# A change to a kernel

A Trainium2 kernel in Tile. Each change is traced through the code before it is run; then its result is given, and at the end why.

## The inputs

From the reference program:

~~~python
D_MODEL = 1024
BATCH = 1
SEQ = 1024
DEPTH = 2
PLE_DIM = 256
N_EVEN = (DEPTH + 1) // 2
N_ODD = DEPTH // 2
S5_WIDTH = D_MODEL // 2
S5_GROUP = 16
S5_GROUPS = S5_WIDTH // S5_GROUP
S5_STATE = 64
SB_HEAD_DIM = 64
SB_HEADS = (D_MODEL // 2) // SB_HEAD_DIM
SB_WIDTH = SB_HEADS * SB_HEAD_DIM
MIX_WIDTH = S5_WIDTH + SB_WIDTH
IN_WIDTH = S5_WIDTH + 3 * SB_WIDTH
Q_BLOCK = 128
POOL_WINDOWS = (2, 4, 8, 16)
POOL_GROUP = D_MODEL // len(POOL_WINDOWS)
D_FF = 4 * D_MODEL
EPS = 1e-6
DT_MIN = 1e-3
DT_MAX = 1e-1
kernel_name = "hybrid_s5_stickbreak_pool_trunk"
_first_inputs = setup_inputs
_narrow_inputs = setup_inputs
~~~

The reference program's inputs, by name, type and shape:

~~~text
x: float32 [1, 1024, 1024]
p: float32 [2, 1, 1024, 256]
ln_mix_even: float32 [1, 1024]
w_in_even: float32 [1, 1024, 2048]
s5_lambda_re: float32 [1, 32, 64]
s5_lambda_im: float32 [1, 32, 64]
s5_log_dt: float32 [1, 32]
s5_b_re: float32 [1, 32, 64, 16]
s5_b_im: float32 [1, 32, 64, 16]
s5_c_re: float32 [1, 32, 16, 64]
s5_c_im: float32 [1, 32, 16, 64]
s5_d: float32 [1, 512]
s5_w_glu: float32 [1, 512, 512]
sb_q_gain: float32 [1, 64]
sb_k_gain: float32 [1, 64]
w_out_even: float32 [1, 1024, 1024]
ln_mix_odd: float32 [1, 1024]
pool_w: float32 [1, 4, 256, 256]
pool_scale: float32 [1, 1024]
ln_mlp: float32 [2, 1024]
w_mlp_up: float32 [2, 1024, 4096]
w_mlp_down: float32 [2, 4096, 1024]
ln_ple: float32 [2, 1024]
w_ple_gate: float32 [2, 1024, 1024]
w_ple_up: float32 [2, 256, 1024]
~~~

## The kernel

This version passes the check below. Parts that the changes do not touch are left out, as marked.

~~~python
import math
from contextlib import ExitStack
import numpy as np
import concourse.bass as bass
import concourse.tile as tile
from concourse import mybir
from concourse.masks import make_identity
F32 = mybir.dt.float32
F32R = mybir.dt.float32r
BF16 = mybir.dt.bfloat16
I32 = mybir.dt.int32
AF = mybir.ActivationFunctionType
ALU = mybir.AluOpType
PSUM = bass.MemoryType.PSUM
P = 128
SEQ = 1024
HT = 512
# ... lines 18 to 25 left out
CST, CST_N = {}, 0
for _n, _w in (("ident", 128), ("sel", 32), ("selT", 128), ("mask", 128), ("corr", 64)):
# ... lines 28 to 30 left out
G_EVEN, G_ODD, G_POOL, G_MLP, G_PLE = 0, 8, 16, (24, 32), (40, 48)
class Kern:
    def __init__(self, ctx, tc, A):
# ... lines 34 to 40 stand in the diff
        if bufs is None:
            bufs = self.bufs.get(tag, 1)
# ... lines 43 to 48 stand in the diff
    def const(self, shape, name, dt=F32):
        return self.sb.tile(shape, dt, tag="c_" + name, name=name, bufs=1)
    def consts(self):
        nc, A, v = self.nc, self.A, self.nc.vector
# ... lines 53 to 55 left out
        self.ident, self.sel, self.selT = cut["ident"], cut["sel"], cut["selT"]
# ... lines 57 to 63 left out
        v.tensor_copy(out=self.identb, in_=cut["ident"])
        v.tensor_copy(out=self.maskb, in_=cut["mask"])
        self.qg = self.const([P, 2], "qg")
# ... lines 67 to 73 stand in the diff
        ap = b[0][0:shape[0], b[1]:b[1] + n]
        b[1] += n
        if dt != F32:
            ap = ap.bitcast(dt)
        if len(shape) > 2:
            names = "abcd"[:len(shape) - 1]
            ap = ap.rearrange(f"p ({' '.join(names)}) -> p {' '.join(names)}", **dict(zip(names, shape[1:])))
# ... lines 81 to 85 left out
    def exp_small(self, x, out):
# ... lines 87 to 91 left out
        v.tensor_scalar(out=k, in0=r, scalar1=1.0 / math.log(2.0), scalar2=MAGIC, op0=ALU.mult, op1=ALU.add)
        v.tensor_single_scalar(out=k, in_=k, scalar=-MAGIC, op=ALU.add)
        v.scalar_tensor_tensor(out=r, in0=k, scalar=-LN2_HI, in1=r, op0=ALU.mult, op1=ALU.add)
        v.scalar_tensor_tensor(out=r, in0=k, scalar=-LN2_LO, in1=r, op0=ALU.mult, op1=ALU.add)
        v.tensor_single_scalar(out=q, in_=r, scalar=1.0 / 5040, op=ALU.mult)
        for c in (720, 120, 24, 6, 2, 1):
            v.scalar_tensor_tensor(out=q, in0=q, scalar=1.0 / c, in1=r, op0=ALU.add, op1=ALU.mult)
        v.scalar_tensor_tensor(out=q, in0=q, scalar=1.0, in1=m, op0=ALU.add, op1=ALU.mult)
        v.tensor_single_scalar(out=k, in_=k, scalar=127.0, op=ALU.add)
# ... lines 101 to 103 left out
    def sincos_small(self, x, s, c):
        v = self.nc.vector
        k, r, r2, ps, pc, m, m1 = (self.s5_small(f"sc{i}") for i in range(7))
        ki = self.s5_small("sci").bitcast(I32)
        kj = self.s5_small("scj").bitcast(I32)
        v.tensor_scalar(out=k, in0=x, scalar1=2.0 / math.pi, scalar2=MAGIC, op0=ALU.mult, op1=ALU.add)
        v.tensor_single_scalar(out=k, in_=k, scalar=-MAGIC, op=ALU.add)
        for i, p in enumerate((PIO2_1, PIO2_2, PIO2_3)):
            v.scalar_tensor_tensor(out=r, in0=k, scalar=-p, in1=x if i == 0 else r, op0=ALU.mult, op1=ALU.add)
        v.tensor_tensor(out=r2, in0=r, in1=r, op=ALU.mult)
        v.tensor_single_scalar(out=ps, in_=r2, scalar=1.0 / 362880, op=ALU.mult)
        for a in (-1.0 / 5040, 1.0 / 120, -1.0 / 6):
            v.scalar_tensor_tensor(out=ps, in0=ps, scalar=a, in1=r2, op0=ALU.add, op1=ALU.mult)
        v.scalar_tensor_tensor(out=ps, in0=ps, scalar=1.0, in1=r, op0=ALU.add, op1=ALU.mult)
        v.tensor_single_scalar(out=pc, in_=r2, scalar=-1.0 / 3628800, op=ALU.mult)
        for a in (1.0 / 40320, -1.0 / 720, 1.0 / 24, -0.5):
            v.scalar_tensor_tensor(out=pc, in0=pc, scalar=a, in1=r2, op0=ALU.add, op1=ALU.mult)
        v.tensor_single_scalar(out=pc, in_=pc, scalar=1.0, op=ALU.add)
# ... lines 122 to 124 left out
        v.tensor_scalar(out=m1, in0=m, scalar1=-1.0, scalar2=1.0, op0=ALU.mult, op1=ALU.add)
# ... lines 126 to 137 left out
    def s5_params(self):
        nc, A = self.nc, self.A
# ... lines 140 to 152 left out
        S = self.s5_small
# ... lines 154 to 159 left out
        AR2 = self.s5t([P, 16, 2, 9])
        AI2 = self.s5t([P, 16, 2, 9])
# ... lines 162 to 179 left out
        v.tensor_tensor(out=fi, in0=t0, in1=t1, op=ALU.subtract)
# ... lines 181 to 183 left out
        for n in (1, 2, 4):
            br_ = AR[:, :, n:n + 1].to_broadcast([P, 16, n])
            bi_ = AI[:, :, n:n + 1].to_broadcast([P, 16, n])
            xr, xi = AR[:, :, 1:n + 1], AI[:, :, 1:n + 1]
            yr, yi = AR[:, :, n + 1:2 * n + 1], AI[:, :, n + 1:2 * n + 1]
            tt = tp[:, :, 0:n]
            mu(yr, xr, br_)
            mu(tt, xi, bi_)
            v.tensor_tensor(out=yr, in0=yr, in1=tt, op=ALU.subtract)
            mu(yi, xr, bi_)
            mu(tt, xi, br_)
            v.tensor_tensor(out=yi, in0=yi, in1=tt, op=ALU.add)
        g.tensor_copy(out=AR2[:, :, 1, :], in_=AR)
        g.tensor_copy(out=AI2[:, :, 1, :], in_=AI)
        self.mag8 = S("mag8")
# ... lines 199 to 203 left out
        for lv in range(9):
            yr, yi = S(f"rr{lv}"), S(f"ri{lv}")
            mu(yr, xr, xr)
            mu(t0, xi, xi)
            v.tensor_tensor(out=yr, in0=yr, in1=t0, op=ALU.subtract)
            v.scalar_tensor_tensor(out=yi, in0=xr, scalar=2.0, in1=xi, op0=ALU.mult, op1=ALU.mult)
            if lv >= 2:
                mu(t0, yr, yr)
                mu(t1, yi, yi)
                v.tensor_tensor(out=t0, in0=t0, in1=t1, op=ALU.add)
                v.tensor_scalar(out=t0, in0=t0, scalar1=-0.5, scalar2=1.5, op0=ALU.mult, op1=ALU.add)
                mu(yr, yr, t0)
                mu(yi, yi, t0)
                self.rot.append((yr, yi))
            xr, xi = yr, yi
        B2 = self.s5t([P, 16, 2, 16])
        tb = self.t([P, 16, 16], "t2", name="tb")
        fr_ = fr.unsqueeze(2).to_broadcast([P, 16, 16])
        fi_ = fi.unsqueeze(2).to_broadcast([P, 16, 16])
        mu(B2[:, :, 0, :], bre, fr_)
        mu(tb, bim, fi_)
        v.tensor_tensor(out=B2[:, :, 0, :], in0=B2[:, :, 0, :], in1=tb, op=ALU.subtract)
        mu(B2[:, :, 1, :], bim, fr_)
        mu(tb, bre, fi_)
        v.tensor_tensor(out=B2[:, :, 1, :], in0=B2[:, :, 1, :], in1=tb, op=ALU.add)
        self.AR2, self.AI2, self.B2 = AR2, AI2, B2
        self.turned = [self.s5t([P, 4, 2, 16]) for _ in range(3)]
        self.cmask = self.s5t([P, P])
        g.memset(self.cmask, 1.0)
# ... lines 233 to 239 stand in the diff
        ms = slice(4 * gt, 4 * gt + 4)
        for lv in range(7):
            n = 1 << lv
            er, ei = (x[:, ms].unsqueeze(2).to_broadcast([P, 4, n]) for x in self.rot[lv])
            xr, xi = co[:, :, 0:n], si[:, :, 0:n]
            yr, yi = co[:, :, n:2 * n], si[:, :, n:2 * n]
            tt = self.t([P, 2, 4, 64], "t2", name="tt")
            ta, tb = tt[:, 0, :, 0:n], tt[:, 1, :, 0:n]
            g.tensor_tensor(out=yr, in0=xr, in1=er, op=ALU.mult)
            g.tensor_tensor(out=ta, in0=xi, in1=ei, op=ALU.mult)
            g.tensor_tensor(out=yi, in0=xr, in1=ei, op=ALU.mult)
            g.tensor_tensor(out=tb, in0=xi, in1=er, op=ALU.mult)
# ... lines 252 to 261 stand in the diff
        neg = lambda o, i: g.tensor_single_scalar(out=o, in_=i, scalar=-1.0, op=ALU.mult)
        g.tensor_copy(out=BS[:, :, 1, :], in_=B2[:, :, 0, :])
        neg(BS[:, :, 0, :], B2[:, :, 1, :])
        g.tensor_copy(out=C2[:, :, 0, :], in_=cre)
# ... lines 266 to 285 stand in the diff
                    nc.tensor.matmul(pk[0:16, m], self.B2[rows, 4 * gt + m, ri, :],
                                     ca[rows, 2 * m + ri].rearrange("p j h -> p (j h)"),
                                     start=(ri == 0), stop=(ri == 1))
            nc.scalar.copy(out=kt[:, g2::2], in_=pk[0:16])
        k0 = kt[:, :, 0:16]
        dI = self.t([16, 8, 16], "t2", name="dI")
# ... lines 292 to 343 stand in the diff
        S = []
        for ri in range(2):
            a, b = t("ra"), t("rb")
            tt(v, a, V[ri], co, ALU.mult)
            tt(v, b, V[1 - ri], si, ALU.mult)
            tt(v, a, a, b, ALU.add if ri == 0 else ALU.subtract)
# ... lines 350 to 366 stand in the diff
                nc.tensor.matmul(py[:, m], U[:, gl], M[:, gl], start=True, stop=False)
                for ri in range(2):
                    nc.tensor.matmul(py[:, m], X[rows, ri, m, :],
                                     ca[rows, 2 * m + ri].rearrange("p j h -> p (j h)"),
# ... lines 371 to 381 stand in the diff
            nc.scalar.copy(out=hi, in_=src)
        else:
# ... lines 384 to 393 stand in the diff
        raw = self.t([P, 1024], tags[0], name="wr")
        hi, lo = (self.t([P, 1024], tags[1], F32R, name="w") for _ in range(2))
        self.nc.sync.dma_start(out=raw, in_=src)
        self.split(raw, hi, lo, hi_eng, self.wlo)
        return tuple(t.rearrange("p (k n) -> p k n", k=K) for t in (hi, lo))
    def gemm(self, ps, w, m, x):
        K = len(x)
        cs = slice(m * P, (m + 1) * P)
        for k in range(K):
            (wh, wl), (xh, xl) = (w[0][:, k, cs], w[1][:, k, cs]), x[k]
            for i, (a, b) in enumerate(((wh, xh), (wl, xh), (wh, xl))):
                self.nc.tensor.matmul(ps, a, b, start=(k == 0 and i == 0), stop=(k == K - 1 and i == 2))
    def gemm_wide(self, ps, w, x):
        for k in range(8):
            xh, xl = x[k]
            for i in range(3):
                for p, (wh, wl) in zip(ps, w):
                    a, b = ((wh, xh), (wl, xh), (wh, xl))[i]
                    self.nc.tensor.matmul(p, a[:, k], b, start=(k == 0 and i == 0), stop=(k == 7 and i == 2))
    def norm_add(self, hf, x, add_eng):
        nc = self.nc
        if self.acc[hf] is None:
            self.acc[hf] = self.t([P, HT], "t2", name="acc")
            nc.scalar.activation(out=self.acc[hf], in_=x, func=AF.Square)
        else:
            sq = self.t([P, HT], "t2", name="sq")
            nc.scalar.activation(out=sq, in_=x, func=AF.Square)
            e = nc.vector if add_eng == "v" else nc.gpsimd
            e.tensor_tensor(out=self.acc[hf], in0=self.acc[hf], in1=sq, op=ALU.add)
    def rsqrt(self, ps, n, out):
        nc, v = self.nc, self.nc.vector
        a = self.t([P, HT], "t2", name="ra")
        nc.scalar.activation(out=a, in_=ps, func=AF.Ln, bias=self.eps, scale=1.0 / n)
        nc.scalar.activation(out=out, in_=a, func=AF.Exp, scale=-0.5)
        nc.scalar.activation(out=a, in_=out, func=AF.Square)
        v.scalar_tensor_tensor(out=a, in0=ps, scalar=n * EPS, in1=a, op0=ALU.add, op1=ALU.mult)
# ... lines 430 to 436 stand in the diff
    def order(self, ins, after):
        if after is not None:
            self.tc.add_manual_dep(ins.ins, after.ins.name, mybir.DependencyInfo(
                mybir.DependencyClass.NoSync, mybir.DependencyReason.DATA), reason="order")
    def gained(self, x, gcol, hi, lo):
# ... lines 442 to 450 stand in the diff
        x = []
        for k in range(0, 8, 2):
            t = self.u([P, 2, HT], "x")
            self.order(self.nc.sync.dma_start(out=t, in_=self.A["x"][hf][:, k:k + 2, :]), after)
            x += [t[:, 0, :], t[:, 1, :]]
        return x
    def proj_u(self):
# ... lines 458 to 461 left out
        x = [[self.u([P, 2, HT], "x") for _ in range(4)] for hf in range(2)]
        load = lambda hf, k: nc.sync.dma_start(out=x[hf][k], in_=self.A["x"][hf][:, 2 * k:2 * k + 2, :])
        w = []
        for k in range(4):
            load(0, k)
            if k < 2:
                w.append(self.wload(self.A["w_in"][k], 8))
            for i in range(2):
                self.final(0, 2 * k + i, x[0][k][:, i, :], G_EVEN, "g")
        for j in (2, 3):
            w.append(self.wload(self.A["w_in"][j], 8))
# ... lines 473 to 479 stand in the diff
        for j in range(4):
            self.put_u(0, j, ps[j])
        for k in range(8):
            self.final(1, k, x[1][k // 2][:, k % 2, :], G_EVEN)
        for j in range(4):
            ps = self.p([P, HT], "mm")
            self.gemm(ps, w[j], 0, self.xg[1])
# ... lines 487 to 500 stand in the diff
                                     in0=sp(ps), in1=sp(self.r[hf]), op=ALU.mult)
    def qk_dst(self, which, hf, j):
        return (self.k if which else self.q)[hf][j // 2][:, j % 2, :]
# ... lines 504 to 510 stand in the diff
        nc.scalar.activation(out=sq, in_=d, func=AF.Square)
        nc.tensor.matmul(self.st[32 * j:32 * j + 32], self.sel, sq, start=True, stop=True)
        if j == 3:
# ... lines 514 to 520 stand in the diff
    def put_v(self, hf, j, ps):
# ... lines 522 to 548 stand in the diff
                    if last:
                        nc.tensor.matmul(pz[:, b1 - b0 - P:b1 - b0], self.identb, self.maskb, start=False, stop=True)
                    nc.scalar.copy(out=zs[:, n * N + b0:n * N + b1], in_=pz[:, 0:b1 - b0])
            v.tensor_single_scalar(out=na.bitcast(I32), in_=zs.bitcast(I32), scalar=-2147483648, op=ALU.bitwise_or)
            v.tensor_single_scalar(out=rz, in_=zs, scalar=0.0, op=ALU.max)
            nc.scalar.activation(out=na, in_=na, func=AF.Exp)
            nc.scalar.activation(out=na, in_=na, func=AF.Ln, bias=1.0)
# ... lines 556 to 576 stand in the diff
                    nc.scalar.copy(out=wT[:, k0 * P:k1 * P], in_=pt[:, 0:(k1 - k0) * P])
                else:
                    v.tensor_copy(out=wT[:, k0 * P:k1 * P], in_=pt[:, 0:(k1 - k0) * P])
            for n, o in enumerate(hs):
                head = 2 * pair + o
                for kb in range(nk):
                    self.last_pe = nc.tensor.matmul(self.avp[64 * o:64 * o + 64, i * P:(i + 1) * P],
                                                    self.v[kb // 2][:, kb % 2, head * 64:head * 64 + 64],
# ... lines 585 to 594 stand in the diff
                yield
            if n >= ahead:
                back(units[n - ahead])
                yield
    def glu(self):
        nc = self.nc
        with self.tc.high_priority():
            for k in range(4):
                self.last_act = nc.scalar.activation(out=self.Y[k], in_=self.Y[k], func=AF.Gelu_apprx_tanh)
                self.order(self.last_act, self.last_y)
            self.preload()
        yield
        w = [self.wload(self.A["w_glu"][i], 4) for i in range(2)]
        sp = lambda x: x.rearrange("p (t c) -> p t c", t=8)
        z = [self.u([P, 8, P], "z") for _ in range(4)]
        for hf in range(2):
            cs = slice(64 * hf, 64 * hf + 64)
            Yp = self.act(4, "Yp")
            for k in range(4):
                self.split(self.Y[k][:, :, cs], *(sp(x) for x in Yp[k]))
            for m in range(4):
                ps = self.p([P, HT], "mm")
                self.gemm(ps, w[m // 2], m % 2, Yp)
                copied = nc.scalar.copy(out=z[m][:, :, cs], in_=sp(ps))
                yield
        with self.tc.high_priority():
            for m in range(4):
                self.last_act = nc.scalar.activation(out=z[m], in_=z[m], func=AF.Sigmoid)
                self.order(self.last_act, copied)
            self.preload()
# ... lines 625 to 653 stand in the diff
                if self.r[hf] is None:
                    self.norm_end(hf)
                hi, lo = hid[hf][m]
                t = self.t([P, HT], "t2", name="relu")
                v.scalar_tensor_tensor(out=t, in0=ps, scalar=0.0, in1=self.r[hf], op0=ALU.max, op1=ALU.mult)
# ... lines 659 to 664 stand in the diff
            for m in range(8):
                ps = self.p([P, HT], "mm")
                self.gemm(ps, dn[m // 2], m % 2, hid[hf])
                v.tensor_tensor(out=h[hf][m], in0=h[hf][m], in1=ps, op=ALU.add)
                if f == 7:
                    self.final(hf, m, h[hf][m], G_PLE[i])
                yield
            if f == 7:
                self.r[hf] = None
    def ple_setup(self, i, hf):
        raw = self.t([P, 2, HT], "wr", name="pt")
        self.nc.sync.dma_start(out=raw, in_=self.A["p"][i, hf])
        hi, lo = self.u([P, 2, HT], "pth", F32R), self.u([P, 2, HT], "ptl", F32R)
        self.split(raw, hi, lo)
        return [(hi[:, k, :], lo[:, k, :]) for k in range(2)]
    def ple(self, i, halves, h):
        nc, v = self.nc, self.nc.vector
        pt = {hf: self.ple_setup(i, hf) for hf in halves}
        x = {hf: self.xg[hf] for hf in halves}
        for n in range(2):
            wu = self.wload(self.A["w_pu"][i, n], 2)
            for m in range(4):
                w = self.wload(self.A["w_gate"][i, 4 * n + m], 8)
                for hf in halves:
                    hk = h[hf][4 * n + m]
                    ps = self.p([P, HT], "mm")
                    self.gemm(ps, w, 0, x[hf])
# ... lines 692 to 698 stand in the diff
                    self.last_act = nc.scalar.activation(out=sg, in_=sg, func=AF.Sigmoid)
                    v.tensor_tensor(out=sg, in0=sg, in1=pu, op=ALU.mult)
                    v.tensor_tensor(out=hk, in0=hk, in1=sg, op=ALU.add)
# ... lines 702 to 708 stand in the diff
    def pool(self, hf, h):
        nc, v = self.nc, self.nc.vector
        xg = self.xg[hf]
        self.preload()
        for m in range(8):
            gi = m // 2
            w = 2 << gi
            ps = self.p([P, HT], "mm")
            if m % 4 == 0:
                pw = self.wload(self.A["pool_w"][m // 4], 4)
            wt = [t[:, 2 * (gi % 2):2 * (gi % 2) + 2] for t in pw]
            self.gemm(ps, wt, m % 2, xg[2 * gi:2 * gi + 2])
            if m == 0:
                self.norm_end(hf)
            z = self.t([P, 16 + HT], "t2", name="pz")
            if hf == 0:
                nc.gpsimd.memset(z[:, 0:16], 0.0)
            else:
                nc.scalar.copy(out=z[:, 0:16], in_=self.halo[:, m, :])
            v.tensor_tensor(out=z[:, 16:], in0=ps, in1=self.r[hf], op=ALU.mult)
            if hf == 0:
                nc.scalar.copy(out=self.halo[:, m, :], in_=z[:, HT:])
            cur, d = z, 1
            for lv in range(gi + 1):
                nx = self.t([P, 16 + HT], "t2", name="win")
                v.tensor_tensor(out=nx[:, 2 * d - 1:], in0=cur[:, 2 * d - 1:], in1=cur[:, d - 1:16 + HT - d], op=ALU.add)
# ... lines 735 to 737 left out
            v.scalar_tensor_tensor(out=cur[:, 16:], in0=cur[:, 16:], scalar=1.0 / w, in1=z[:, 16:],
                                   op0=ALU.mult, op1=ALU.subtract)
            v.scalar_tensor_tensor(out=h[m], in0=cur[:, 16:], scalar=self.gain[:, G_POOL + m:G_POOL + m + 1], in1=h[m],
                                   op0=ALU.mult, op1=ALU.add)
            self.final(hf, m, h[m], G_MLP[1])
            yield
        self.r[hf] = None
    def preload(self):
        load = lambda: self.nc.scalar.preload_act_table_set("natural_log_exp_and_others")
        if self.last_act is None:
            return load()
        with self.tc.issue_after(self.last_act.ins):
            load()
    def build(self):
        nc, v = self.nc, self.nc.vector
        self.acc, self.av, self.pair_end, self.last_act = {}, {}, {}, None
        self.xg, self.r = [None, None], [None, None]
        self.wlo = "v"
        self.preload()
# ... lines 757 to 794 stand in the diff
            run(self.mlp(0, f, (0, 1), h))
        self.halo = self.const([P, 8, 16], "halo")
        run(self.ple(0, (0,), h))
        ple_b = self.ple(0, (1,), h)
# ... lines 799 to 805 stand in the diff
        run(self.mlp(1, 1, (0,), h))
        run(self.mlp(1, 0, (1,), h))
        run(self.mlp(1, 1, (1,), h))
# ... lines 809 to 814 stand in the diff
def run(gen):
    for _ in gen:
        pass
def weaving(main, bg, rate):
    due = 0.0
    for at in main:
        due += rate
        while due >= 1.0:
            next(bg, None)
            due -= 1.0
        yield at
def weave(main, bg, rate):
    run(weaving(main, bg, rate))
def _layout(inp):
    f = {k: np.asarray(a) for k, a in inp.items()}
    c = np.ascontiguousarray
    col = lambda a: a.reshape(-1, P).T
    A = {}
    def cols(w, n):
        k = w.shape[0] // P
        return c(w.reshape(k, P, -1, n).transpose(2, 1, 0, 3).reshape(-1, P, k * n))
    A["x"] = c(f["x"][0].T.reshape(8, P, 2, HT).transpose(2, 1, 0, 3))
# ... lines 837 to 843 stand in the diff
    A["w_pu"] = np.stack([cols(w, 512) for w in f["w_ple_up"]])
    A["pool_w"] = c(f["pool_w"][0].reshape(2, 2, 2, P, 256).transpose(0, 3, 1, 2, 4).reshape(2, P, 1024))
    st = lambda a: a.reshape(16, 2, 64, -1).transpose(1, 2, 0, 3).reshape(P, -1)
    ld = np.broadcast_to(f["s5_log_dt"][0][:, None], (32, 64))
    A["s5par"] = c(np.concatenate([st(f["s5_lambda_re"][0]), st(f["s5_lambda_im"][0]), st(ld)], 1))
    A["s5b"] = c(np.stack([st(f["s5_b_re"][0]), st(f["s5_b_im"][0])], 1).reshape(P, 2, 16, 16))
    A["s5c"] = c(np.stack([st(f[n][0].transpose(0, 2, 1)) for n in ("s5_c_re", "s5_c_im")], 1).reshape(P, 2, 16, 16))
    A["d16"] = c(f["s5_d"][0].reshape(32, 16).T)
    two = lambda a: np.concatenate([a, a])[:, None]
    A["gain"] = c(np.concatenate(
        [col(f["ln_mix_even"][0]), col(f["ln_mix_odd"][0]), col(f["pool_scale"][0]), col(f["ln_mlp"][0]), col(f["ln_mlp"][1]),
         col(f["ln_ple"][0]), col(f["ln_ple"][1]), two(f["sb_q_gain"][0]), two(f["sb_k_gain"][0])], 1))
    cst = np.zeros((P, CST_N), np.float32)
    put = lambda n, a: cst.__setitem__((slice(None), slice(CST[n][0], CST[n][0] + CST[n][1])), a)
    i = np.arange(P)
    put("ident", np.eye(P))
    sel = np.zeros((P, 32))
    sel[i, i // 64] = 1
    put("sel", sel)
    selT = np.zeros((P, P))
    for j in range(4):
        selT[32 * j + i // 64, i] = 1
    put("selT", selT)
    put("mask", np.where(i[None, :] < i[:, None], 0.0, NEG))
    corr = np.ones((4, 16))
    for g in range(4):
        w = 2 << g
        corr[g, :w] = w / (np.arange(w) + 1.0)
    put("corr", np.broadcast_to(corr.reshape(1, 64), (P, 64)))
    A["cst"] = cst
    return A
def kernel(**inputs):
    import concourse.bacc as _bacc
    from concourse.bass_utils import run_bass_kernel_spmd as _run
    nc = _bacc.Bacc("TRN2", target_bir_lowering=False, num_devices=1)
    arrays, A = {}, {}
    for name, a in _layout(inputs).items():
        arrays["in_" + name] = a
        A[name] = nc.dram_tensor("in_" + name, a.shape, mybir.dt.from_np(a.dtype), kind="ExternalInput").ap()
    A["out"] = nc.dram_tensor("out_h", (8, P, SEQ), F32, kind="ExternalOutput").ap()
# ... lines 884 to 887 left out
    got = np.asarray(r.results[0]["out_h"])
    return np.ascontiguousarray(got.reshape(1024, SEQ).T)[None]
~~~

## The check

Each version is built for the chip and then run in the instruction-level simulator with its race detector on. The run must end, and the outputs must be finite and agree with the reference within bounds. A version can fail by a data race, a semaphore race, a deadlock, NaN or inf, wrong values, a read of memory that it has not written, or a refusal by the build. The simulator fills memory that was never written with NaN and refuses most reads of bytes that still belong to an earlier tile. Tile gives a tile its slot at its first write; tiles of one tag take their slots in the order in which the code first writes them, while other ready work may be reordered; a deadlock over slots is found when the kernel is built. The race detector takes semaphore waits and drains, with what follows from them, as order. Queue order serves between TensorE's matmuls and transposes, except in the row-tile case below; on another engine it does not order a compute instruction's write after an earlier compute instruction's read, whatever the distance. It also counts as data races, when nothing orders them, two engines on one PSUM bank and 32-partition quadrant, reads included; two matmuls from different row tiles of one tiling mode into one bank and quadrant; and two Pool instructions in which different Q7 cores both read or both write the same 16 partitions, the cores being counted from each operand's start partition. A wait on an engine's compute instruction covers its earlier compute instructions. Most reads of SBUF or PSUM bytes last written under another tensor's name are refused, padding included.

## Change 1, to the kernel above

~~~diff
--- before.py
+++ after.py
@@ -34,7 +34,7 @@
         self.tc, self.nc, self.A = tc, tc.nc, A
         self.sb = ctx.enter_context(tc.tile_pool(name="sb", bufs=1))
         self.ps = ctx.enter_context(tc.tile_pool(name="ps", bufs=1, space=PSUM))
-        self.bufs = dict(t2=7, u=36, r0=1, r1=1, wr=2, wh=8, mm=2, b1=6)
+        self.bufs = dict(t2=7, u=28, at=8, r0=1, r1=1, wr=2, wh=8, mm=2, z=2, b=2, av=1, st=1)
         self.n = 0
     def t(self, shape, tag, dt=F32, name=None, bufs=None):
         self.n += 1
@@ -43,6 +43,8 @@
         return self.sb.tile(shape, dt, tag=tag, name=f"{name or tag}_{self.n}", bufs=bufs)
     def u(self, shape, name, dt=F32):
         return self.t(shape, "u", dt, name)
+    def a(self, shape, name, dt=F32):
+        return self.t(shape, "at", dt, name)
     def p(self, shape, tag, dt=F32):
         self.n += 1
         return self.ps.tile(shape, dt, tag=tag, name=f"{tag}_{self.n}", bufs=self.bufs[tag])
@@ -67,7 +69,7 @@
         v.tensor_single_scalar(out=self.qg[:, 0:1], in_=self.gain[:, 56:57], scalar=0.125, op=ALU.mult)
         v.tensor_copy(out=self.qg[:, 1:2], in_=self.gain[:, 57:58])
     def s5_block(self):
-        self.blk = [[self.u([P, 1024], "s5blk"), 0] for _ in range(4)]
+        self.blk = [[self.t([P, 1024], "wh", name="s5blk"), 0] for _ in range(4)]
     def s5t(self, shape, dt=F32):
         n = int(np.prod(shape[1:]))
         b = next(b for b in self.blk if b[1] + n <= 1024)
@@ -233,7 +235,7 @@
         g.memset(self.cmask[:, 0:1], 0.0)
     def s5_tables(self, gt):
         g = self.nc.gpsimd
-        tab = self.u([P, 2, 4, P], "tab")
+        tab = self.a([P, 2, 4, P], "tab")
         co, si = tab[:, 0], tab[:, 1]
         g.memset(co[:, :, 0:1], 1.0)
         g.memset(si[:, :, 0:1], 0.0)
@@ -252,10 +254,23 @@
             g.tensor_tensor(out=yr, in0=yr, in1=ta, op=ALU.subtract)
             g.tensor_tensor(out=yi, in0=yi, in1=tb, op=ALU.add)
         return tab
-    def s5_products(self, gt):
+    def s5_prod(self, gt, x, xs, j0, name, e):
+        ms = slice(4 * gt, 4 * gt + 4)
+        out = self.a([P, 8, 8, 16], name)
+        for lo in (0, 4):
+            sl = slice(lo, lo + 4)
+            tmp = self.t([P, 4, 8, 16], "t2", name=name + "t")
+            wide = lambda t: t.rearrange("p m r h -> p (m r) h")[:, sl].unsqueeze(2).to_broadcast([P, 4, 8, 16])
+            pw = lambda t: t[:, ms, :, j0:j0 + 8].rearrange("p m r j -> p (m r) j")[:, sl].unsqueeze(3).to_broadcast([P, 4, 8, 16])
+            e.tensor_tensor(out=out[:, sl], in0=wide(x), in1=pw(self.AR2), op=ALU.mult)
+            e.tensor_tensor(out=tmp, in0=wide(xs), in1=pw(self.AI2), op=ALU.mult)
+            e.tensor_tensor(out=out[:, sl], in0=out[:, sl], in1=tmp, op=ALU.add)
+        return out
+    def s5_pass(self, gt):
         nc = self.nc
         v, g = nc.vector, nc.gpsimd
         ms = slice(4 * gt, 4 * gt + 4)
+        Y = self.Y[gt]
         B2 = self.B2[:, ms]
         BS, C2, CS = self.turned
         cre, cim = self.cc[:, 0, ms], self.cc[:, 1, ms]
@@ -266,20 +281,13 @@
         neg(C2[:, :, 1, :], cim)
         neg(CS[:, :, 0, :], cim)
         neg(CS[:, :, 1, :], cre)
-        def prod(x, xs, j0, name, e):
-            out = self.u([P, 8, 8, 16], name)
-            tmp = self.u([P, 8, 8, 16], name + "t")
-            X = x.rearrange("p m r h -> p (m r) h").unsqueeze(2).to_broadcast([P, 8, 8, 16])
-            XS = xs.rearrange("p m r h -> p (m r) h").unsqueeze(2).to_broadcast([P, 8, 8, 16])
-            pw = lambda t: t[:, ms, :, j0:j0 + 8].rearrange("p m r j -> p (m r) j").unsqueeze(3).to_broadcast([P, 8, 8, 16])
-            e.tensor_tensor(out=out, in0=X, in1=pw(self.AR2), op=ALU.mult)
-            e.tensor_tensor(out=tmp, in0=XS, in1=pw(self.AI2), op=ALU.mult)
-            e.tensor_tensor(out=out, in0=out, in1=tmp, op=ALU.add)
-            return out
-        ca = prod(C2, CS, 0, "ca", g)
-        kt = self.u([16, 8, P], "kt")
+        ca = self.s5_prod(gt, C2, CS, 0, "ca", g)
+        vs = self.s5_prod(gt, B2, BS, 1, "vs", v)
+        yield
+        tab = self.s5_tables(gt)
+        kt = self.a([16, 8, P], "kt")
         for g2 in range(2):
-            pk = self.p([P, 4, P], "b1")
+            pk = self.p([P, 4, P], "z")
             rows = slice(64 * g2, 64 * g2 + 64)
             for m in range(4):
                 for ri in range(2):
@@ -292,52 +300,48 @@
         v.tensor_tensor(out=dI, in0=self.ident[0:16, 0:16].unsqueeze(1).to_broadcast([16, 8, 16]),
                         in1=self.d16[:, 8 * gt:8 * gt + 8].unsqueeze(2).to_broadcast([16, 8, 16]), op=ALU.mult)
         v.tensor_tensor(out=k0, in0=k0, in1=dI, op=ALU.add)
-        M = self.u([P, 8, P], "M")
+        M = self.a([P, 8, P], "M")
         g.memset(M, 0.0)
         for s in range(8):
             r = 7 - s
             nc.sync.dma_start(out=M[16 * r:16 * r + 16, :, 16 * s:P], in_=kt[:, :, 0:P - 16 * s])
-        vs = prod(B2, BS, 1, "vs", v)
-        VT = self.u([P, 8, P], "VT")
+        yield
+        VT = self.a([P, 8, P], "VT")
         for hb in range(2):
-            pt = self.p([P, 4, P], "b1")
+            pt = self.p([P, 4, P], "z")
             for i in range(4):
                 nc.tensor.transpose(pt[:, i], vs[:, 4 * hb + i].rearrange("p r h -> p (r h)"), self.ident)
             nc.scalar.copy(out=VT[:, 4 * hb:4 * hb + 4], in_=pt)
-        return ca, M, VT
-    def s5_turn_u(self, us):
-        nc = self.nc
-        uT = self.u([P, 8, 8, 16], "uT")
+        yield
+        uT = self.a([P, 8, 8, 16], "uT")
         for hb in range(2):
-            pt = self.p([P, 4, P], "b1")
+            pt = self.p([P, 4, P], "z")
             for i in range(4):
-                nc.tensor.transpose(pt[:, i], us[:, 4 * hb + i, :], self.ident)
+                nc.tensor.transpose(pt[:, i], Y[:, 4 * hb + i, :], self.ident)
             r1 = 7 - 4 * hb
             dst = uT[:, :, r1 - 3:r1 + 1, :][:, :, ::-1, :].rearrange("p g r h -> p r g h")
             nc.scalar.copy(out=dst, in_=pt.rearrange("p r (g h) -> p r g h", h=16))
-        U = self.u([P, 8, P], "U")
+        yield
+        U = self.a([P, 8, P], "U")
         for hb in range(2):
-            pt = self.p([P, 4, P], "b1")
+            pt = self.p([P, 4, P], "z")
             for i in range(4):
                 nc.tensor.transpose(pt[:, i], uT[:, 4 * hb + i].rearrange("p r h -> p (r h)"), self.ident)
             nc.scalar.copy(out=U[:, 4 * hb:4 * hb + 4], in_=pt)
-        return U
-    def s5_pass(self, gt, U, ca, M, VT, tab, Y):
-        nc = self.nc
-        v, g = nc.vector, nc.gpsimd
-        ms = slice(4 * gt, 4 * gt + 4)
+        yield
         co, si = tab[:, 0], tab[:, 1]
         mg = self.t([P, 4, P], "t2", name="mg")
         g.tensor_tensor(out=mg, in0=self.cmask.unsqueeze(1).to_broadcast([P, 4, P]),
                         in1=self.mag8[:, ms].unsqueeze(2).to_broadcast([P, 4, P]), op=ALU.mult)
         V = []
         for ri in range(2):
-            pv = self.p([P, 4, P], "b1")
+            pv = self.p([P, 4, P], "z")
             for gl in range(8):
                 m, g2 = gl // 2, gl % 2
                 nc.tensor.matmul(pv[64 * g2:64 * g2 + 64, m], VT[:, 2 * m + ri, 64 * g2:64 * g2 + 64], U[:, gl],
                                  start=True, stop=True)
             V.append(pv)
+        yield
         t = lambda nm: self.t([P, 4, P], "t2", name=nm)
         fl = lambda x: x.rearrange("p m c -> p (m c)")
         tt = lambda e, o, a, b, op: e.tensor_tensor(out=o, in0=a, in1=b, op=op)
@@ -350,17 +354,19 @@
             s = t("rs")
             v.tensor_tensor_scan(out=fl(s), data0=fl(mg), data1=fl(a), initial=0.0, op0=ALU.mult, op1=ALU.add)
             S.append(s)
-        X = self.u([P, 2, 4, P], "X")
+            yield
+        X = self.a([P, 2, 4, P], "X")
         g.memset(X[:, :, :, 0:1], 0.0)
         n = P - 1
         for ri in range(2):
             o, b = X[:, ri, :, 1:], t("rb")[:, :, 0:n]
             tt(v, o, S[ri][:, :, 0:n], co[:, :, 0:n], ALU.mult)
-            tt(v, b, S[1 - ri][:, :, 0:n], si[:, :, 0:n], ALU.mult)
+            tt(g, b, S[1 - ri][:, :, 0:n], si[:, :, 0:n], ALU.mult)
             tt(v, o, o, b, ALU.subtract if ri == 0 else ALU.add)
-        yT = self.u([P, 8, 8, 16], "yT")
+            yield
+        yT = self.a([P, 8, 8, 16], "yT")
         for g2 in range(2):
-            py = self.p([P, 4, P], "b1")
+            py = self.p([P, 4, P], "z")
             rows = slice(64 * g2, 64 * g2 + 64)
             for m in range(4):
                 gl = 2 * m + g2
@@ -371,11 +377,13 @@
                                      start=False, stop=(ri == 1))
             nc.scalar.copy(out=yT[:, :, g2::2, :].rearrange("p t g h -> p g t h"),
                            in_=py.rearrange("p g (t h) -> p g t h", h=16))
+        yield
         for hb in range(2):
-            pt = self.p([P, 4, P], "b1")
+            pt = self.p([P, 4, P], "z")
             for i in range(4):
                 nc.tensor.transpose(pt[:, i], yT[:, 4 * hb + i].rearrange("p g h -> p (g h)"), self.ident)
             self.last_y = nc.scalar.copy(out=Y[:, 4 * hb:4 * hb + 4, :], in_=pt)
+        yield
     def split(self, src, hi, lo, hi_eng="a", lo_eng="v"):
         nc = self.nc
         if hi_eng == "a":
@@ -384,10 +392,10 @@
             nc.vector.tensor_copy(out=hi, in_=src)
         e = nc.vector if lo_eng == "v" else nc.gpsimd
         e.tensor_tensor(out=lo, in0=src, in1=hi.bitcast(F32), op=ALU.subtract)
-    def act(self, K, name):
+    def act(self, K, name, tag="u"):
         out = []
         for k in range(0, K, 2):
-            hi, lo = self.u([P, 2, HT], name + "h", F32R), self.u([P, 2, HT], name + "l", F32R)
+            hi, lo = (self.t([P, 2, HT], tag, F32R, name + e) for e in "hl")
             out += [(hi[:, i, :], lo[:, i, :]) for i in range(2)]
         return out
     def wload(self, src, K, tags=("wr", "wh"), hi_eng="a"):
@@ -430,7 +438,7 @@
         v.tensor_scalar(out=a, in0=a, scalar1=-0.5 / n, scalar2=1.5, op0=ALU.mult, op1=ALU.add)
         v.tensor_tensor(out=out, in0=out, in1=a, op=ALU.mult)
     def norm_end(self, hf):
-        ps = self.p([P, HT], "b1")
+        ps = self.p([P, HT], "st")
         self.nc.tensor.matmul(ps, self.ones, self.acc[hf], start=True, stop=True)
         self.r[hf] = self.t([P, HT], f"r{hf}")
         self.rsqrt(ps, 1024.0, self.r[hf])
@@ -442,9 +450,9 @@
         g = self.gain[:, gcol:gcol + 1]
         self.nc.scalar.activation(out=hi, in_=x, func=AF.Copy, scale=g)
         self.nc.vector.scalar_tensor_tensor(out=lo, in0=x, scalar=g, in1=hi.bitcast(F32), op0=ALU.mult, op1=ALU.subtract)
-    def final(self, hf, k, x, gcol, add_eng="v"):
+    def final(self, hf, k, x, gcol, add_eng="v", tag="u"):
         if k == 0:
-            self.acc[hf], self.xg[hf] = None, self.act(8, "xg")
+            self.acc[hf], self.xg[hf] = None, self.act(8, "xg", tag)
         self.gained(x, gcol + k, *self.xg[hf][k])
         self.norm_add(hf, x, add_eng)
     def load_x(self, hf, after=None):
@@ -473,7 +481,7 @@
         self.consts()
         for k in range(4):
             load(1, k)
-        ps = [self.p([P, HT], "b1") for _ in range(4)]
+        ps = [self.p([P, HT], tag) for tag in "zzbb"]
         self.gemm_wide(ps[0:2], w[0:2], self.xg[0])
         self.norm_end(0)
         self.gemm_wide(ps[2:4], w[2:4], self.xg[0])
@@ -487,14 +495,16 @@
             if j == 0:
                 self.norm_end(1)
             self.put_u(1, j, ps)
-    def proj(self, halves, m0, put):
-        w = [self.wload(self.A["w_in"][m0 + j], 8) for j in range(4)]
-        for hf in halves:
-            for j in range(4):
-                ps = self.p([P, HT], "mm")
-                self.gemm(ps, w[j], 0, self.xg[hf])
-                put(hf, j, ps)
-                yield
+    def proj(self, hf, m0, put):
+        load = lambda j: self.wload(self.A["w_in"][m0 + j], 8)
+        w = [load(0), load(1)]
+        for j in range(4):
+            ps = self.p([P, HT], "mm")
+            self.gemm(ps, w[j], 0, self.xg[hf])
+            put(hf, j, ps)
+            if j < 2:
+                w.append(load(j + 2))
+            yield
     def put_u(self, hf, j, ps):
         sp = lambda x: x.rearrange("p (c t) -> p c t", t=8)
         self.nc.vector.tensor_tensor(out=self.Y[j][:, :, 64 * hf:64 * hf + 64].rearrange("p t c -> p c t"),
@@ -504,7 +514,7 @@
     def put_qk(self, which, hf, j, ps):
         nc, v = self.nc, self.nc.vector
         if j == 0:
-            self.st = self.p([P, HT], "b1")
+            self.st = self.p([P, HT], "st")
         sq = self.t([P, HT], "t2", name="sq")
         d = self.qk_dst(which, hf, j)
         v.tensor_tensor(out=d, in0=ps, in1=self.r[hf], op=ALU.mult)
@@ -514,7 +524,7 @@
             r = self.t([P, HT], "t2", name="rq")
             self.rsqrt(self.st, 64.0, r)
             for i in range(4):
-                pb = self.p([P, HT], "b1")
+                pb = self.p([P, HT], "b")
                 nc.tensor.matmul(pb, self.selT[32 * i:32 * i + 2], r[32 * i:32 * i + 2], start=True, stop=True)
                 d = self.qk_dst(which, hf, i)
                 v.scalar_tensor_tensor(out=d, in0=d, scalar=self.qg[:, which:which + 1], in1=pb, op0=ALU.mult, op1=ALU.mult)
@@ -522,27 +532,27 @@
         nc = self.nc
         t = self.t([P, HT], "t2", name="vT")
         nc.vector.tensor_tensor(out=t, in0=ps, in1=self.r[hf], op=ALU.mult)
-        pt = self.p([P, 4, P], "b1")
+        pt = self.p([P, 4, P], "b")
         for i in range(4):
             nc.tensor.transpose(pt[:, i], t[:, i * P:(i + 1) * P], self.ident)
         for i in range(2):
             nc.scalar.copy(out=self.v[2 * hf + i][:, :, j * P:(j + 1) * P], in_=pt[:, 2 * i:2 * i + 2])
-    def attention(self, hf):
+    def attention(self):
         nc, v = self.nc, self.nc.vector
-        self.av[hf] = []
-        heads = ((0, 1),) if hf == 0 else ((0,), (1,))
-        units = [(pair, i, hs) for pair in range(4) for i in range(4) for hs in heads]
+        self.av = [[], []]
+        units = [(hf, pair, i, hs) for hf in range(2) for pair in range(4) for i in range(4)
+                 for hs in (((0, 1),), ((0,), (1,)))[hf]]
         state = {}
         def front(unit):
-            pair, i, hs = unit
+            hf, pair, i, hs = unit
             nk = 4 * hf + i + 1
             N = nk * P
-            zs, na, rz = (self.u([P, SEQ], nm)[:, 0:len(hs) * N] for nm in ("zs", "na", "rz"))
+            zs, na, rz = (self.a([P, SEQ], nm)[:, 0:len(hs) * N] for nm in ("zs", "na", "rz"))
             for n, o in enumerate(hs):
                 rows = slice(64 * o, 64 * o + 64)
                 for b0 in range(0, N, HT):
                     b1 = min(N, b0 + HT)
-                    pz = self.p([P, HT], "b1")
+                    pz = self.p([P, HT], "z")
                     last = b1 == N
                     nc.tensor.matmul(pz[:, 0:b1 - b0], self.q[hf][pair // 2][rows, pair % 2, i * P:(i + 1) * P],
                                      self.k[b0 // HT][pair // 2][rows, pair % 2, 0:b1 - b0], start=True, stop=not last)
@@ -556,21 +566,21 @@
             for n in range(len(hs)):
                 rev = slice((n + 1) * N - 1, n * N - 1 if n else None, -1)
                 v.tensor_tensor_scan(out=rz[:, rev], data0=na[:, rev], data1=rz[:, rev], initial=0.0, op0=ALU.add, op1=ALU.add)
-            v.tensor_tensor(out=zs, in0=zs, in1=rz, op=ALU.subtract)
+            nc.gpsimd.tensor_tensor(out=zs, in0=zs, in1=rz, op=ALU.subtract)
             nc.scalar.activation(out=zs, in_=zs, func=AF.Exp)
             state[unit] = zs, na
         def back(unit):
-            pair, i, hs = unit
+            hf, pair, i, hs = unit
             nk = 4 * hf + i + 1
             if i == 0 and hs[0] == 0:
-                self.avp = self.p([P, HT], "b1")
+                self.avp = self.p([P, HT], "av")
                 if pair % 2 == 0:
-                    self.avs = self.u([P, 2, HT], "av")
+                    self.av[hf] += self.act(2, "av")
             zs, wT = state.pop(unit)
             n_all = len(hs) * nk
             for k0 in range(0, n_all, 4):
                 k1 = min(n_all, k0 + 4)
-                pt = self.p([P, HT], "b1")
+                pt = self.p([P, HT], "b")
                 for kb in range(k0, k1):
                     nc.tensor.transpose(pt[:, (kb - k0) * P:(kb - k0 + 1) * P], zs[:, kb * P:(kb + 1) * P], self.ident)
                 if k0 == 0:
@@ -585,10 +595,8 @@
                                                     wT[:, (n * nk + kb) * P:(n * nk + kb + 1) * P],
                                                     start=(kb == 0), stop=(kb == nk - 1))
             if i == 3 and hs[-1] == 1:
-                nc.scalar.copy(out=self.avs[:, pair % 2, :], in_=self.avp)
-                self.av[hf].append(self.avs[:, pair % 2, :])
-                self.pair_end[hf, pair] = self.last_pe
-        ahead = 3 if hf else 2
+                self.split(self.avp, *self.av[hf][pair])
+        ahead = 3
         for n in range(len(units) + ahead):
             if n < len(units):
                 front(units[n])
@@ -625,29 +633,31 @@
         for m in range(4):
             nc.vector.tensor_tensor(out=self.Y[m], in0=self.Y[m], in1=z[m], op=ALU.mult)
         yield
-    def mixed(self, hf):
-        mix = self.act(8, "mix")
+    def out_s5(self, hf, h):
+        mix = self.act(4, "mix")
         for m in range(4):
             nat = lambda x: x.rearrange("p (c t) -> p t c", t=8)
             self.split(self.Y[m][:, :, 64 * hf:64 * hf + 64], *(nat(x) for x in mix[m]))
-        for m in range(4):
-            self.split(self.av[hf][m], *mix[4 + m])
-        return mix
-    def w_out(self, hf, mix, h):
+        yield from self.w_out(0, hf, mix, h)
+    def w_out(self, part, hf, mix, h):
         for n in range(8):
-            w = self.wload(self.A["w_out"][n], 8)
+            if n % 2 == 0:
+                w = self.wload(self.A["w_out"][4 * part + n // 2], 4)
             ps = self.p([P, HT], "mm")
-            self.gemm(ps, w, 0, mix)
+            self.gemm(ps, w, n % 2, mix)
             self.nc.vector.tensor_tensor(out=h[n], in0=h[n], in1=ps, op=ALU.add)
-            self.final(hf, n, h[n], G_MLP[0])
+            if part == 1:
+                self.final(hf, n, h[n], G_MLP[0])
             yield
-    def mlp(self, i, f, halves, h):
+    def mlp(self, i, f, halves, h, tag="at"):
         nc, v = self.nc, self.nc.vector
-        up = [self.wload(self.A["w_up"][i, 4 * f + m], 8) for m in range(4)]
+        load = lambda m: self.wload(self.A["w_up"][i, 4 * f + m], 8)
+        n_up = 2 if tag == "wh" else 4
+        up = [load(m) for m in range(n_up)]
         hid = {}
         for hf in halves:
             x = self.xg[hf]
-            hid[hf] = self.act(4, "hid")
+            hid[hf] = self.act(4, "hid", tag)
             for m in range(4):
                 ps = self.p([P, HT], "mm")
                 self.gemm(ps, up[m], 0, x)
@@ -659,6 +669,8 @@
                 nc.scalar.activation(out=hi, in_=t, func=AF.Square)
                 nc.scalar.activation(out=t, in_=t, func=AF.Square)
                 nc.gpsimd.tensor_tensor(out=lo, in0=t, in1=hi.bitcast(F32), op=ALU.subtract)
+                if m + n_up < 4:
+                    up.append(load(m + n_up))
                 yield
         dn = [self.wload(self.A["w_down"][i, 4 * f + n], 4) for n in range(4)]
         for hf in halves:
@@ -692,7 +704,7 @@
                     if self.r[hf] is None:
                         self.preload()
                         self.norm_end(hf)
-                    pu = self.p([P, HT], "b1")
+                    pu = self.p([P, HT], "z")
                     self.gemm(pu, wu, m, pt[hf])
                     sg = self.t([P, HT], "t2", name="sg")
                     v.tensor_tensor(out=sg, in0=ps, in1=self.r[hf], op=ALU.mult)
@@ -702,7 +714,7 @@
                     if i == 1:
                         nc.sync.dma_start(out=self.A["out"][4 * n + m, :, hf * HT:(hf + 1) * HT], in_=hk)
                     else:
-                        self.final(hf, 4 * n + m, hk, G_ODD)
+                        self.final(hf, 4 * n + m, hk, G_ODD, tag="at")
                     yield
         for hf in halves:
             self.r[hf] = None
@@ -757,38 +769,34 @@
         self.Y = [self.u([P, 8, P], "Y") for _ in range(4)]
         self.proj_u()
         self.s5_params()
-        def s5_all():
-            for gt in range(4):
-                tab = self.s5_tables(gt)
-                pr = self.s5_products(gt)
-                yield
-                U = self.s5_turn_u(self.Y[gt])
-                self.s5_pass(gt, U, *pr, tab, self.Y[gt])
-                yield
-            yield from self.glu()
-        s5 = s5_all()
+        s5 = chain(*(self.s5_pass(gt) for gt in range(4)))
         self.k, self.q, self.v = [[], []], [[], []], []
         def kvq(hf):
             self.k[hf] = [self.u([P, 2, HT], "k") for _ in range(2)]
-            yield from self.proj((hf,), 8, lambda *a: self.put_qk(1, *a))
+            yield from self.proj(hf, 8, lambda *a: self.put_qk(1, *a))
             self.v += [self.u([P, 2, HT], "v") for _ in range(2)]
-            yield from self.proj((hf,), 12, self.put_v)
+            yield from self.proj(hf, 12, self.put_v)
             self.q[hf] = [self.u([P, 2, HT], "q") for _ in range(2)]
-            yield from self.proj((hf,), 4, lambda *a: self.put_qk(0, *a))
-        weave(kvq(0), s5, 0.5)
-        attA = self.attention(0)
-        weave(weaving(kvq(1), s5, 0.25), attA, 2.5)
-        weave(attA, s5, 0.5)
+            yield from self.proj(hf, 4, lambda *a: self.put_qk(0, *a))
+        att = self.attention()
+        h = [None, None]
+        kv = chain(kvq(0), kvq(1))
+        weave(steps(kv, 16), s5, 2.6)
         run(s5)
+        weave(kv, att, 3)
         self.r = [None, None]
+        weave(self.glu(), att, 1.5)
         self.wlo = "g"
-        attB = self.attention(1)
-        h = [self.load_x(0), None]
-        weave(self.w_out(0, self.mixed(0), h[0]), attB, 4)
-        run(attB)
-        run(self.mlp(0, 0, (0,), h))
-        h[1] = self.load_x(1, self.last_pe)
-        run(self.w_out(1, self.mixed(1), h[1]))
+        for hf in range(2):
+            h[hf] = self.load_x(hf)
+            weave(self.out_s5(hf, h[hf]), att, 1.5)
+        weave(self.w_out(1, 0, self.av[0], h[0]), att, 3)
+        solo = self.mlp(0, 0, (0,), h, "wh")
+        weave(steps(solo, 4), att, 4)
+        run(att)
+        run(steps(solo, 4))
+        run(self.w_out(1, 1, self.av[1], h[1]))
+        run(solo)
         run(self.mlp(0, 1, (0, 1), h))
         run(self.mlp(0, 0, (1,), h))
         for f in range(2, 8):
@@ -799,7 +807,7 @@
         run(steps(ple_b, 2))
         run(self.pool(0, h[0]))
         run(ple_b)
-        solo = self.mlp(1, 0, (0,), h)
+        solo = self.mlp(1, 0, (0,), h, "u")
         run(steps(solo, 4))
         run(self.pool(1, h[1]))
         run(solo)
@@ -809,6 +817,9 @@
         for f in range(2, 8):
             run(self.mlp(1, f, (0, 1), h))
         run(self.ple(1, (0, 1), h))
+def chain(*gens):
+    for gen in gens:
+        yield from gen
 def steps(gen, n):
     for _ in range(n):
         yield next(gen)
@@ -837,7 +848,7 @@
     A["p"] = c(f["p"][:, 0].transpose(0, 2, 1).reshape(2, 2, P, 2, HT).transpose(0, 3, 2, 1, 4))
     A["w_in"] = cols(f["w_in_even"][0], 128)
     A["w_glu"] = cols(f["s5_w_glu"][0], 256)
-    A["w_out"] = cols(f["w_out_even"][0], 128)
+    A["w_out"] = np.concatenate([cols(w, 256) for w in f["w_out_even"][0].reshape(2, 512, 1024)])
     A["w_up"] = np.stack([cols(w, 128) for w in f["w_mlp_up"]])
     A["w_down"] = np.stack([np.concatenate([cols(b, 256) for b in w.reshape(8, 512, 1024)]) for w in f["w_mlp_down"]])
     A["w_gate"] = np.stack([cols(w, 128) for w in f["w_ple_gate"]])
~~~

### Trace

**Step 1. The hunks in order.**
- `bufs`: `u` 36→28, new `at`=8, `wh`=8 kept. PSUM tag `b1` is split into `z`2, `b`2, `av`1, `st`1, with `mm`2.
- `s5_block` moves four blocks from `u` to `wh`.
- `s5_tables`, `s5_prod`, `s5_pass`: tiles in `at`, half-size temporaries in `t2`, yields added, one product moved to Pool.
- `act` and `final` take a tag. `norm_end` uses `st`.
- `proj_u` takes banks "zzbb". `proj` loads two weights ahead. `put_qk` and `put_v` use `st` and `b`.
- `attention` is one generator over both halves, with `ahead = 3`, `at` tiles, and a split straight from `avp`.
- `mixed` gives way to `out_s5` plus a two-part `w_out`; `w_out` is re-laid in the host layout.
- `mlp` takes a tag. With "wh" it loads two up weights first.
- `ple` uses `z` and sends its final to `at`. `build` has a new weave.

**Step 2. PSUM banks.** 2+2+2+1+1 = 8 banks. In `proj_u` the four wide outputs take z, z, b, b and the norm takes `st`. In `s5_pass` the two `pv` tiles hold both `z` slots, and the next `z` is `py`, after both have been read. `self.st` is held from j=0 to j=3, with no `norm_end` between. This closes on the counts.

**Step 3. The new layout.** Part 0 covers input rows 0–511 and part 1 rows 512–1023, four column blocks of 256 each. `4 * part + n // 2` with `n % 2` picks the right 128 columns. K is 4 and `mix` has four entries. The indices agree.

**Step 4. New operands.** The Pool instructions `tt(g, b, S[1 - ri]..., si...)` and `zs - rz` read and write SBUF only. `self.split(self.avp, ...)` runs with `wlo` not passed, so its low part is on VectorE, which may read one PSUM input; `hi` is in SBUF. These are legal.

**Step 5. `at` in the S5 passes.** Ten tiles share eight slots: ca, vs, tab, kt, M, VT, uT, U, X, yT. Before X, vs (read by VT) and kt (read by the M transfers) can be free. Does ca block X? Slots come from a free pool, so it does not. At X the live tiles are ca, tab, M, U and X.

**Step 6. `at` in attention.** Three units ahead keep zs and na: 6 tiles. `front(3)` adds zs, na and rz: 9 against 8. `rz` of unit 3 waits for `back(0)`. That work uses `b`, `av` and `u` and already owned tiles, and depends on nothing in `front(3)`. It may be reordered ahead, so this is no cycle.

**Step 7. Python order of q[1].** kv has 24 yields; 16 are spent, then 8 remain at rate 3, giving 24 attention steps. `front(n)` is step 4+2(n-3), so `front(16)` is step 30, after q[1] exists. k[1] was complete at kv step 16.

**Step 8. `u`.** In `proj_u`: x 8, xg 16, Y 4 = 28, exactly full. At `out_s5(1)`: Y4, k4, v4, q2, av0 4, h 8, av1 2 = 28, and `mix` wants more. Attention is at step 24+15+12 = 51, which is `back(23)`, so av1's first pair comes earlier in the code. The first mix pair can use the slots of q[1][0], k[0][0] and k[1][0], free after `front(31)`; that work needs neither `u` nor `mm`. The second pair uses Y[0] and Y[1]. No cycle results. In `w_out(1, 0, ...)` the xg tiles may wait, but the gemms that release av0 need no xg slot.

**Step 9. `wh` during S5.** Four blocks plus two weights (hi and lo) fill 8. `proj` loads j+2 after gemm j, so slots come back in order.

**Step 10. The solo MLP on `wh`, first four steps.** `up` takes 2+2 and hid pair 0 takes 2. up2 and up3 take 2 each as up0 and up1 are released, then hid pair 1 takes 2. The peak is 8. Each wait is on a gemm earlier in the code, so it closes.

**Step 11. The solo MLP, steps 5–8.** `run(steps(solo, 4))` resumes at `dn = [self.wload(...) for n in range(4)]`. All four weights are created here, before any down gemm, 8 tiles by name. hid holds 4, so dn0 and dn1 fill `wh`. dn2 and dn3 wait for down gemms m=0..1 and m=2..3. Those gemms are ready, and their `mm` tiles are next in `mm` order. dn2 then takes dn0's slots and dn3 takes dn1's. The fourth yield is after m=3. The state is hid 4 + dn2 2 + dn3 2 = 8, every `wh` slot owned. `self.gemm(ps, dn[m // 2], m % 2, hid[hf])` still has m=4..7 to run; these are the last readers of all eight.

**Step 12. What follows in the code.** `run(self.w_out(1, 1, self.av[1], h[1]))` comes before `run(solo)`. Its n=0 does `self.wload(self.A["w_out"][4], 4)`, whose hi and lo need two `wh` slots. Can the remaining solo gemms be moved ahead, as `back(0)` was in step 6? Down gemm m=4 writes `ps = self.p([P, HT], "mm")`, and that tile stands in the tag's order behind the eight `mm` tiles of `w_out(1, 1)`. Tiles of one tag are first written in code order. So:
- the w_out weight waits for a `wh` slot, held by dn2, dn3 or hid;
- dn2 waits for gemms m=4 and 5, and hid waits for m=7;
- gemm m=4 waits for its turn in `mm`, behind w_out's n=0 gemm;
- that gemm waits for the w_out weight.

The cycle is closed. Could the w_out weight get a slot before dn3? The same order rule on `wh` puts dn3 first. Two free `mm` banks do not help, since order, not capacity, binds.

**Step 13. The remaining places.** `ple_b` writes xg[1] into `at` while xg[0] owns all 8. `pool(0)` releases those, and the `mm` tiles of the two ple_b steps do not depend on the blocked write, so no cycle forms. The later solo uses tag "u": 8+8+4+8 = 28, and its dn weights take all 8 `wh` slots only when `run(solo)` resumes, after `pool(1)`. `ple(1)` needs 8+16+4 = 28.

**Step 14. Weighing.** No earlier race or wrong index was found. The cycle between `wh` and `mm` at `w_out(1, 1)` holds on every schedule, and slot deadlocks are found at build, before anything runs. The forecast is a deadlock.

Verdict before the run: it deadlocks (chance of passing: 7 in 100).

### Result

The version deadlocked.

~~~text
DeadlockException: Deadlock detected!
Tile w_931_5094 (needed by I-5097, InstTensorCopy from kernel.py::390) is waiting for a slot of tag 'wh' of pool 'sb' (bufs=8); all of that tag's slots are held by hidh_866_4706, hidh_868_4708, hidl_867_4707, hidl_869_4709, w_921_5026, w_922_5027, w_924_5032, w_925_5033.
Tile wr_952_5188 (needed by I-5191, InstDMACopy from kernel.py::404) is waiting for a slot of tag 'wr' of pool 'sb' (bufs=2); all of that tag's slots are held by wr_930_5093, wr_945_5144.
If the tiles on a line above must be live at the same time, raise bufs= for their tag or give some of them another tag.
  line 895, in kernel: with tile.TileContext(nc) as tc:
~~~

## Trying a fix

Steps 11 and 12 found it: the four `hid` tiles 866 to 869, dn2 (`w_921`, `w_922`) and dn3 (`w_924`, `w_925`) own all of `wh`, and `w_931` is the first weight of `w_out(1, 1)`. `wr_952`, its third weight's raw tile, merely queues behind `wr_930` and `wr_945`.

~~~diff
--- before.py
+++ after.py
@@ -795,7 +795,6 @@
         weave(steps(solo, 4), att, 4)
         run(att)
-        run(steps(solo, 4))
+        run(solo)
         run(self.w_out(1, 1, self.av[1], h[1]))
-        run(solo)
         run(self.mlp(0, 1, (0, 1), h))
         run(self.mlp(0, 0, (1,), h))
~~~

Down gemms m=4 to m=7 now take their `mm` tiles before those of `w_out(1, 1)`, so dn2, dn3 and hid are released without any later weight. In `w_out(1, 1)` the `u` peak is h 8, xg 16 and av1 4, exactly 28. The half-1 state is untouched by the solo pass. What remains is a fault that the build stop hid: a race, a lifetime or an order in the `at` handover around `ple_b` and `pool`. Chance of passing: 75 in 100.

The patched version passed the check.

The run confirms that finishing solo before `w_out(1, 1)` breaks the cycle and that no further fault stops the check; the patched version was not run on a chip. This cures the fault. It gives up the change's placing of down gemms m=4 to 7 between `w_out(1, 1)` and `mlp(0, 1, ...)`. The later paused solo needs no such mend, since it stops after its up stage and holds no `dn` weight.

## Why change 1 failed

The deciding rule is stated with the check: tiles of one tag are first written in the order of the code. A gemm whose operands are ready therefore still waits for its `mm` tile's turn, even with a bank free.

The earlier kernel kept hid in `u` and ran that MLP whole before the half-1 `w_out`, so no unfinished down gemm held a `wh` slot there. The one MLP that it did pause stopped after the up stage.

On a chip. The build stops while the instructions are being ordered, so no program exists and nothing reaches a chip.

The trace in hindsight. The forecast of a deadlock was right, and steps 11 and 12 decided it: the `wh` owners they list are the ones the message prints. Steps 6 and 8 rested on ready work being moved ahead of a blocked tile. The failing message names no `at` or `u` tile, and the patched version keeps those arrangements and passes, which supports both. The message shows the `wh` and `wr` waits but not the `mm` one, so that half of step 12 rests on the code; the pass of the patched version, which changes only the order of solo and w_out, agrees with it.

To carry over. When a generator is paused between stages and other code runs before it resumes, list the slots that its unfinished work still holds. Check that the code in between needs none of them while sharing a tag, here `mm`, whose first-write order puts the resumed work behind it.
